# Starting block 0's expert gathers during group 0, with the sample scores and early stores moved off the gather ring's critical path

A Trainium2 kernel in raw Bass, reviewed for correctness before it was run.

## The reference

~~~python
import math, functools
import jax, jax.numpy as jnp
from jax import lax
import numpy as np
D_MODEL = 1024
BATCH = 1
SEQ = 1024
DEPTH = 1
DEC_BATCH = 8
DEC_SEQ = 4
PAST_LEN = 4096
PAGE_SIZE = 128
N_META = 16
POOL_WIDTH = D_MODEL // 2
POOL_WINDOWS = (2, 4, 8, 16)
POOL_GROUPS = len(POOL_WINDOWS)
POOL_GROUP_DIM = POOL_WIDTH // POOL_GROUPS
POOL_STATE = max(POOL_WINDOWS) - 1
HEAD_DIM = 64
N_HEADS = (D_MODEL // 2) // HEAD_DIM
N_KV_HEADS = 2
GROUP = N_HEADS // N_KV_HEADS
WINDOW = 128
ATTN_BLOCK = 128
ATTN_SCALE = HEAD_DIM ** -0.5
NUM_BUCKETS = 32
MAX_DISTANCE = 128
Q_DIM = N_HEADS * HEAD_DIM
KV_DIM = N_KV_HEADS * HEAD_DIM
OFF_Q = POOL_WIDTH
OFF_K = OFF_Q + Q_DIM
OFF_V = OFF_K + KV_DIM
OFF_GA = OFF_V + KV_DIM
OFF_GB = OFF_GA + D_MODEL
IN_DIM = OFF_GB + D_MODEL
PEER_HEADS = 8
N_KEYS = 128
N_EXPERTS = N_KEYS * N_KEYS
PEER_TOPK = 16
PEER_QDIM = 256
PEER_HALF = PEER_QDIM // 2
PEER_BLOCK = 128
ALPHA = (2 * DEPTH) ** 0.25
BETA = (8 * DEPTH) ** -0.25
LN_EPS = 1e-5
kernel_name = 'hybrid_pool_swa_peer_step'
def layer_norm(x, g, b):
    xf = x.astype(jnp.float32)
    mu = jnp.mean(xf, axis=-1, keepdims=True)
    var = jnp.mean(jnp.square(xf - mu), axis=-1, keepdims=True)
    return ((xf - mu) * lax.rsqrt(var + LN_EPS) * g + b).astype(x.dtype)
def rel_bucket(dist):
    n = jnp.maximum(dist, 0)
    max_exact = NUM_BUCKETS // 2
    large = max_exact + (jnp.log(jnp.maximum(n, max_exact).astype(jnp.float32) / max_exact)
                         / math.log(MAX_DISTANCE / max_exact)
                         * (NUM_BUCKETS - max_exact)).astype(jnp.int32)
    large = jnp.minimum(large, NUM_BUCKETS - 1)
    return jnp.where(n < max_exact, n, large)
def rel_bias(table, dist):
    b = table[rel_bucket(dist)].astype(jnp.float32)
    b = jnp.moveaxis(b, -1, 0)
    return b.reshape(N_KV_HEADS, GROUP, *dist.shape)
def sink_softmax(s, sink):
    sk = sink.astype(jnp.float32).reshape(N_KV_HEADS, GROUP, 1, 1)
    m = jnp.maximum(jnp.max(s, axis=-1, keepdims=True), sk)
    e = jnp.exp(s - m)
    return e / (jnp.sum(e, axis=-1, keepdims=True) + jnp.exp(sk - m))
def pool_mixer(p_new, p_prev, pos0, w_pool_mix, pool_scale):
    B, S, _ = p_new.shape
    ext = jnp.concatenate([p_prev, p_new], axis=1)
    cs = jnp.cumsum(ext.astype(jnp.float32), axis=1)
    cs = jnp.concatenate([jnp.zeros_like(cs[:, :1]), cs], axis=1)
    end = cs[:, POOL_STATE + 1:]
    pos = pos0 + jnp.arange(S)
    outs = []
    for g, w in enumerate(POOL_WINDOWS):
        sl = slice(g * POOL_GROUP_DIM, (g + 1) * POOL_GROUP_DIM)
        start = cs[:, POOL_STATE + 1 - w:POOL_STATE + 1 - w + S, sl]
        cnt = jnp.minimum(w, pos + 1).astype(jnp.float32)[None, :, None]
        outs.append((end[..., sl] - start) / cnt)
    pooled = jnp.stack(outs, axis=2) - p_new.reshape(B, S, POOL_GROUPS, POOL_GROUP_DIM).astype(jnp.float32)
    mixed = jnp.einsum('bsgc,gcd->bsgd', pooled.astype(p_new.dtype), w_pool_mix).reshape(B, S, POOL_WIDTH)
    return mixed * pool_scale, ext[:, -POOL_STATE:]
def swa_prompt(q, k, v, sink, rel_table):
    B, T = q.shape[:2]
    pad = (-T) % ATTN_BLOCK
    Tp = T + pad
    nb = Tp // ATTN_BLOCK
    padf = lambda a: jnp.pad(a, ((0, 0), (pad, 0), (0, 0), (0, 0)))
    qb = padf(q).reshape(B, nb, ATTN_BLOCK, N_KV_HEADS, GROUP, HEAD_DIM)
    kb = padf(k).reshape(B, nb, ATTN_BLOCK, N_KV_HEADS, HEAD_DIM)
    vb = padf(v).reshape(B, nb, ATTN_BLOCK, N_KV_HEADS, HEAD_DIM)
    shift = lambda a: jnp.concatenate([jnp.zeros_like(a[:, :1]), a[:, :-1]], axis=1)
    kk = jnp.concatenate([shift(kb), kb], axis=2)
    vv = jnp.concatenate([shift(vb), vb], axis=2)
    qi = jnp.arange(ATTN_BLOCK)[:, None]
    kj = jnp.arange(2 * ATTN_BLOCK)[None, :]
    dist = ATTN_BLOCK + qi - kj
    kpos = (jnp.arange(nb)[:, None] - 1) * ATTN_BLOCK + jnp.arange(2 * ATTN_BLOCK)[None, :] - pad
    mask = ((dist >= 0) & (dist < WINDOW))[None] & (kpos >= 0)[:, None, :]
    bias = rel_bias(rel_table, dist)
    s = jnp.einsum('bnqkgd,bnskd->bnkgqs', qb, kk).astype(jnp.float32) * ATTN_SCALE + bias
    s = jnp.where(mask[None, :, None, None], s, -jnp.inf)
    p = sink_softmax(s, sink)
    o = jnp.einsum('bnkgqs,bnskd->bnqkgd', p.astype(vv.dtype), vv).reshape(B, Tp, Q_DIM)[:, pad:]
    w = min(WINDOW, T)
    return o, k[:, -w:], v[:, -w:]
def swa_sample(q, k, v, ck, cv, sink, rel_table, pos0):
    B, S = q.shape[:2]
    W = ck.shape[1]
    kk = jnp.concatenate([ck, k], axis=1)
    vv = jnp.concatenate([cv, v], axis=1)
    qpos = pos0 + jnp.arange(S)
    kpos = jnp.concatenate([pos0 - W + jnp.arange(W), qpos])
    dist = qpos[:, None] - kpos[None, :]
    mask = (dist >= 0) & (dist < WINDOW)
    bias = rel_bias(rel_table, dist)
    qg = q.reshape(B, S, N_KV_HEADS, GROUP, HEAD_DIM)
    s = jnp.einsum('bqkgd,bskd->bkgqs', qg, kk).astype(jnp.float32) * ATTN_SCALE + bias
    s = jnp.where(mask, s, -jnp.inf)
    p = sink_softmax(s, sink)
    o = jnp.einsum('bkgqs,bskd->bqkgd', p.astype(vv.dtype), vv).reshape(B, S, Q_DIM)
    return o, kk[:, -W:], vv[:, -W:]
def peer(x, w_query, sub_keys, expert_u, expert_v):
    B, T, D = x.shape
    n = B * T
    pad = (-n) % PEER_BLOCK
    xt = jnp.pad(x.reshape(n, D), ((0, pad), (0, 0))).reshape(-1, PEER_BLOCK, D)
    def block(xb):
        q = (xb @ w_query).reshape(PEER_BLOCK, PEER_HEADS, 2, PEER_HALF)
        sc = jnp.einsum('thcd,hcnd->thcn', q, sub_keys).astype(jnp.float32)
        top_s, top_i = lax.top_k(sc, PEER_TOPK)
        cand = top_s[:, :, 0, :, None] + top_s[:, :, 1, None, :]
        cand_idx = top_i[:, :, 0, :, None] * N_KEYS + top_i[:, :, 1, None, :]
        best_s, best_j = lax.top_k(cand.reshape(PEER_BLOCK, PEER_HEADS, -1), PEER_TOPK)
        idx = jnp.take_along_axis(cand_idx.reshape(PEER_BLOCK, PEER_HEADS, -1), best_j, axis=-1)
        gate = jax.nn.softmax(best_s, axis=-1)
        u = jnp.take(expert_u, idx, axis=0)
        h = jax.nn.gelu(jnp.einsum('td,thkd->thk', xb, u).astype(jnp.float32), approximate=False)
        wgt = (gate * h).astype(xb.dtype)
        return jnp.einsum('thk,thkd->td', wgt, jnp.take(expert_v, idx, axis=0))
    y = lax.map(block, xt).reshape(-1, D)[:n]
    return y.reshape(B, T, D)
def layer_step(x, pool_prev, pos0, attn_fn, w_in, w_pool_mix, pool_scale, w_up_pool, w_up_attn,
               w_out, ln1_g, ln1_b, peer_w_query, peer_sub_keys, peer_u, peer_v, ln2_g, ln2_b):
    B, T, _ = x.shape
    z = x @ w_in
    p = z[..., :OFF_Q]
    q = z[..., OFF_Q:OFF_K].reshape(B, T, N_HEADS, HEAD_DIM)
    k = z[..., OFF_K:OFF_V].reshape(B, T, N_KV_HEADS, HEAD_DIM)
    v = z[..., OFF_V:OFF_GA].reshape(B, T, N_KV_HEADS, HEAD_DIM)
    g_pool = jax.nn.sigmoid(z[..., OFF_GA:OFF_GB])
    g_attn = jax.nn.sigmoid(z[..., OFF_GB:])
    pool_out, pool_state = pool_mixer(p, pool_prev, pos0, w_pool_mix, pool_scale)
    attn_out, k_state, v_state = attn_fn(q, k, v)
    m = g_pool * (pool_out @ w_up_pool) + g_attn * (attn_out @ w_up_attn)
    x = layer_norm(ALPHA * x + m @ w_out, ln1_g, ln1_b)
    x = layer_norm(ALPHA * x + peer(x, peer_w_query, peer_sub_keys, peer_u, peer_v), ln2_g, ln2_b)
    return x, k_state, v_state, pool_state
def setup_inputs(seed: int = 0) -> dict:
    key = jax.random.key(seed)
    ks = jax.random.split(key, 24)
    nrm = lambda k, shape, scale: jax.random.normal(k, shape, jnp.float32) * scale
    w_cache = min(WINDOW, PAST_LEN)
    return {
        'x_prompt': nrm(ks[0], (BATCH, SEQ, D_MODEL), 1.0),
        'x_sample': nrm(ks[1], (DEC_BATCH, DEC_SEQ, D_MODEL), 1.0),
        'cache_k': nrm(ks[2], (DEPTH, DEC_BATCH, w_cache, N_KV_HEADS, HEAD_DIM), 1.0),
        'cache_v': nrm(ks[3], (DEPTH, DEC_BATCH, w_cache, N_KV_HEADS, HEAD_DIM), 1.0),
        'state_pool': nrm(ks[4], (DEPTH, DEC_BATCH, POOL_STATE, POOL_WIDTH), 1.0),
        'meta_tokens': nrm(ks[5], (N_META, D_MODEL), 1.0),
        'rel_bias_table': nrm(ks[6], (NUM_BUCKETS, N_HEADS), 0.5),
        'w_in': nrm(ks[7], (DEPTH, D_MODEL, IN_DIM), D_MODEL ** -0.5),
        'w_pool_mix': nrm(ks[8], (DEPTH, POOL_GROUPS, POOL_GROUP_DIM, POOL_GROUP_DIM), POOL_GROUP_DIM ** -0.5),
        'pool_scale': 1.0 + nrm(ks[9], (DEPTH, POOL_WIDTH), 0.1),
        'attn_sinks': nrm(ks[10], (DEPTH, N_HEADS), 1.0),
        'w_up_pool': nrm(ks[11], (DEPTH, POOL_WIDTH, D_MODEL), POOL_WIDTH ** -0.5),
        'w_up_attn': nrm(ks[12], (DEPTH, Q_DIM, D_MODEL), Q_DIM ** -0.5),
        'w_out': nrm(ks[13], (DEPTH, D_MODEL, D_MODEL), BETA * D_MODEL ** -0.5),
        'ln1_g': 1.0 + nrm(ks[14], (DEPTH, D_MODEL), 0.02),
        'ln1_b': nrm(ks[15], (DEPTH, D_MODEL), 0.02),
        'peer_w_query': nrm(ks[16], (DEPTH, D_MODEL, PEER_HEADS * PEER_QDIM), D_MODEL ** -0.5),
        'peer_sub_keys': nrm(ks[17], (DEPTH, PEER_HEADS, 2, N_KEYS, PEER_HALF), PEER_HALF ** -0.5),
        'peer_u': nrm(ks[18], (DEPTH, N_EXPERTS, D_MODEL), D_MODEL ** -0.5),
        'peer_v': nrm(ks[19], (DEPTH, N_EXPERTS, D_MODEL), BETA),
        'ln2_g': 1.0 + nrm(ks[20], (DEPTH, D_MODEL), 0.02),
        'ln2_b': nrm(ks[21], (DEPTH, D_MODEL), 0.02),
    }
def reference(x_prompt, x_sample, cache_k, cache_v, state_pool, meta_tokens, rel_bias_table, w_in,
              w_pool_mix, pool_scale, attn_sinks, w_up_pool, w_up_attn, w_out, ln1_g, ln1_b,
              peer_w_query, peer_sub_keys, peer_u, peer_v, ln2_g, ln2_b):
    B = x_prompt.shape[0]
    meta = jnp.broadcast_to(meta_tokens.astype(x_prompt.dtype)[None], (B, N_META, D_MODEL))
    xp = jnp.concatenate([meta, x_prompt], axis=1)
    xs = x_sample
    kps, vps, sps, kss, vss, sss = [], [], [], [], [], []
    for l in range(DEPTH):
        lw = (w_in[l], w_pool_mix[l], pool_scale[l], w_up_pool[l], w_up_attn[l], w_out[l],
              ln1_g[l], ln1_b[l], peer_w_query[l], peer_sub_keys[l], peer_u[l], peer_v[l],
              ln2_g[l], ln2_b[l])
        attn_p = functools.partial(swa_prompt, sink=attn_sinks[l], rel_table=rel_bias_table)
        pool_zero = jnp.zeros((B, POOL_STATE, POOL_WIDTH), xp.dtype)
        xp, kp, vp, sp = layer_step(xp, pool_zero, 0, attn_p, *lw)
        attn_s = functools.partial(swa_sample, ck=cache_k[l], cv=cache_v[l], sink=attn_sinks[l],
                                   rel_table=rel_bias_table, pos0=PAST_LEN)
        xs, ksm, vsm, ssm = layer_step(xs, state_pool[l], PAST_LEN, attn_s, *lw)
        kps.append(kp); vps.append(vp); sps.append(sp)
        kss.append(ksm); vss.append(vsm); sss.append(ssm)
    return (xp[:, N_META:], xs, jnp.stack(kps), jnp.stack(vps), jnp.stack(sps),
            jnp.stack(kss), jnp.stack(vss), jnp.stack(sss))
_drawn_inputs = setup_inputs
def setup_inputs(seed=0):
    import zlib
    import numpy as np
    out = dict(_drawn_inputs(seed))
    spreads = {}
    factors = {'meta_tokens': 2.724, 'attn_sinks': 8.0, 'ln2_g': 2.948, 'ln2_b': 2.748}
    for name, (base, spread) in spreads.items():
        noise = np.random.default_rng([zlib.crc32(name.encode()), seed]).standard_normal(out[name].shape)
        drawn = base * np.exp(spread * noise) if base else spread * noise
        out[name] = __import__('jax').numpy.asarray(drawn.astype(out[name].dtype))
    for name, factor in factors.items():
        out[name] = (out[name] * factor).astype(out[name].dtype)
    return out
~~~

## The kernel before

This version passed the check below.

Parts that the change does not touch are left out, as marked.

~~~python
from contextlib import ExitStack
from functools import partial
import concourse.bass as bass
from concourse import mybir
F32 = mybir.dt.float32
I32 = mybir.dt.int32
U32 = mybir.dt.uint32
ALU = mybir.AluOpType
ACT = mybir.ActivationFunctionType
AX = mybir.AxisListType
P = 128
D = 1024
DC = D // P
GROUPS = 4
BLK = 2
GN = BLK * P
META = 16
SAMP = 32
SEQS = 8
DSEQ = 4
X0 = META + SAMP
COLS = X0 + GN
HD = 64
HPK = 4
WIN = 128
HIST = 16
PSTATE = 15
SCALE = HD ** -0.5
ALPHA = 2.0 ** 0.25
EPS = 1e-5
NEG = -1e30
HEADS = 8
TOPK = 16
SLOTS = HEADS * TOPK
RING = 8
BODY = 2 * RING
BATCH = 4
BODIES = SLOTS // BODY
PE_SLOTS = [k for k in range(BODY) if k % BATCH != BATCH - 1]
PE_TILES = RING - RING // BATCH
DVE_TILES = RING // BATCH
QUARTERS = P // SAMP
WR = 4
POS_K, POS_V, POS_IN, POS_UP, POS_OUT, POS_QRY, POS_END = 0, 1, 2, 26, 34, 42, 60
HOLES = (58, 59)
UNITS = POS_END - len(HOLES)
N_IN = POS_UP - POS_IN
N_UP = POS_OUT - POS_UP
N_OUT = POS_QRY - POS_OUT
N_QRY = HOLES[0] - POS_QRY
FIRST_OVER_B = 2048 // (SAMP + GN)
PROJ = 2 + N_IN
# ... lines 53 to 56 left out
LOADS = [loads_upto(POS_END - WR + s) for s in range(WR)]
def wait(eng, sem, value):
    if not isinstance(value, int) or value > 0:
        eng.wait_ge(sem, value)
def hold(eng, sem, value):
    eng.wait_ge(sem, value)
    eng.nop(nofuse=True)
# ... lines 64 to 70 left out
QUERY_STEPS = ((0, 1, -1, -2), (2, 3, -3, -4))
def layer_kernel(nc, xT, xT_extra, x_rows, xs_rows, w_a, w_q, uv, table, sinks, sink_rows, w_mix, pool_scale,
# ... lines 73 to 75 left out
    with ExitStack() as ctx:
        def sb(name, shape, dt=F32):
            return ctx.enter_context(nc.sbuf_tensor(name, shape, dt))
        def sem(name):
            return ctx.enter_context(nc.semaphore(name))
# ... lines 81 to 131 left out
        hw = sb("hw", [P, 2, BATCH])
        diag = sb("diag", [P, RING, P])
        ring = sb("ring", [P, RING, 2 * D])
        def early(tile, off, *dims):
            size = 1
            for d in dims:
                size *= d
            ap = ring[:, tile, off:off + size]
            if len(dims) == 2:
                return ap.rearrange("p (a b) -> p a b", a=dims[0])
            if len(dims) == 3:
                return ap.rearrange("p (a b c) -> p a b c", a=dims[0], b=dims[1])
            return ap
        kX = early(0, 0, SEQS, WIN + DSEQ)
        sPool = early(1, 0, 4, SEQS, PSTATE + DSEQ)
        sT1 = early(1, 640, SEQS, PSTATE + DSEQ)
        sT2 = early(1, 832, SEQS, PSTATE + DSEQ)
        sQ = early(1, 1024, 4, 32)
        sBias = early(2, 0, 2, 288)
        sS = early(2, 576, 2, 288)
        sPT = early(2, 1152, 2, 384)
        sV = early(1, 1152, P)
        vX = early(3, 0, SEQS, P)
        sMask = early(3, 1024, 2, 288)
        sSmall = early(3, 1600, 16)
        sSink = early(3, 1620, 2)
        flip = early(4, 0, P)
        onehot = early(4, 128, 384)
        lmask = early(4, 512, 384)
        line = early(4, 896, 384)
        tab = early(4, 1280, HEADS)
        sel = early(5, 0, HEADS, P)
        sScores = ring[0:SAMP, 6, :]
        def scores_of(b):
            return big[:, b * 2048:(b + 1) * 2048]
        gates = big[:, :].rearrange("p (a b) -> p a b", a=16)
        S = [att[:, 0:1024], att[:, 1024:2048]]
        PT = att[:, 2048:3072]
        t1 = att[:, 0:4 * (HIST + GN)].rearrange("p (a b) -> p a b", a=4)
        t2 = att[:, 4 * (HIST + GN):8 * (HIST + GN)].rearrange("p (a b) -> p a b", a=4)
        ln1g, ln1b = att[:, 0:1024], att[:, 1024:2048]
        pj = [ctx.enter_context(nc.psum_tensor(f"pj{n}", [P, 512], F32)) for n in range(2)]
        acc = ctx.enter_context(nc.psum_tensor("acc", [P, D], F32))
        wide = [ctx.enter_context(nc.psum_tensor(f"wide{n}", [P, D], F32)) for n in range(2)]
        consts = sem("consts")
# ... lines 177 to 186 left out
        unit_done = sem("unit_done")
        proj_evac = sem("proj_evac")
        gate_sig = sem("gate_sig")
        pool_ready = sem("pool_ready")
# ... lines 191 to 200 left out
        gmax_ready, gexp_done = sem("gmax_ready"), sem("gexp_done")
        cur_ready = [sem(f"cur_ready{n}") for n in range(BLK)]
        samp_scores, samp_got, samp_in = sem("samp_scores"), sem("samp_got"), sem("samp_in")
        x4_in = sem("x4_in")
        carried = sem("carried")
        idx_ready = sem("idx_ready")
        gathered = [sem(f"gathered{n}") for n in range(RING)]
        slot_free = sem("slot_free")
        vslot_free = sem("vslot_free")
        accv_ready = sem("accv_ready")
        dot_done, gelu_done, w_ready, diag_done = sem("dot_done"), sem("gelu_done"), sem("w_ready"), sem("diag_done")
        acc_done, acc_read = sem("acc_done"), sem("acc_read")
        ln2_var, ln2_std, y_ready = sem("ln2_var"), sem("ln2_std"), sem("y_ready")
        y_out = [sem(f"y_out{n}") for n in range(BLK)]
        ys_out = sem("ys_out")
        states_out = sem("states_out")
        early_out = sem("early_out")
        N_CONSTS = 9
        EARLY_STORES = 14
        def lo(g, width):
            return 0 if first(g) else width
        block = ctx.enter_context(nc.Block())
        @block.sync
        def _(sp):
            for dst, src in ((ident[:, :], ident_c), (iota[:, :], iota_c),
                             (sink[:, :], sinks.partition_broadcast(P)), (wmix[:, :, :], w_mix),
                             (pscale[:, :], pool_scale), (ln2g[:, :], ln2_g.partition_broadcast(P)),
                             (ln2b[:, :], ln2_b.partition_broadcast(P)), (flip, flip_c), (sel4[:, :], sel4_c)):
                sp.dma_start(dst, src).then_inc(consts, 16)
            def load_unit(g, pos, it=0):
                before, done = pos - WR, g * UNITS + it * WR
                if before < 0:
                    before, done = before + POS_END, done - UNITS
                    before -= WR if before in HOLES else 0
                if pos >= WR or not first(g):
                    wait(sp, unit_done, done + (ordinal(before) + 1))
                s = pos % WR
# ... lines 238 to 256 left out
            def load_rest(g):
                first_loop = WR + (POS_UP - WR) % WR
                for pos in range(WR, first_loop):
                    load_unit(g, pos)
                load_loop(g, first_loop, POS_UP - first_loop)
                for b in range(BLK):
                    wait(sp, cur_ready[b], g)
                    sp.dma_start(x1n[:, b, :],
                                 x_rows[bass.ds(g * BLK + b, 1)].rearrange("o p d -> (o p) d")).then_inc(xr_in, 16)
                load_loop(g, POS_UP, N_UP)
                wait(sp, o_ready, g * 4 + 4)
                wait(sp, s_pt, 2)
                sp.dma_start(ln1g, ln1_g.partition_broadcast(P)).then_inc(ln1_in, 16)
                sp.dma_start(ln1b, ln1_b.partition_broadcast(P)).then_inc(ln1_in, 16)
                load_loop(g, POS_OUT, N_OUT)
                if not first(g):
                    store_block(g, 0)
                load_loop(g, POS_QRY, N_QRY)
            def store_block(g, b):
                wait(sp, y_ready, (g - 1) * BLK + (b + 1))
                dst = y_prompt[bass.ds((g - 1) * BLK + b, 1)].rearrange("o p d -> (o p) d")
                sp.dma_start(dst, x1c[:, b, :]).then_inc(y_out[b], 16)
            for dst, src in ((onehot[0:32], onehot_c), (lmask[0:HEADS], linemask_c), (tab[0:32], table),
                             (sel[0:DSEQ], sel_c)):
                sp.dma_start(dst, src).then_inc(bias_in, 16)
            sp.wait_ge(line_sb, 1)
            sp.dma_start(line_scratch, line[0:HEADS]).then_inc(line_st, 16)
            sp.wait_ge(line_st, 16)
            window = bass.AP(line_scratch.tensor, 0, [[1, P], [384, HEADS], [1, 2 * P]])
            sp.dma_start(att[:, 0:2048].rearrange("p (h j) -> p h j", h=HEADS), window).then_inc(line_ld, 16)
            for s in range(SEQS):
                sp.dma_start(kX[:, s, 0:WIN], ckT[:, s, :]).then_inc(early_in, 16)
            sp.dma_start(vX, cv_rows).then_inc(early_in, 16)
            for c in range(4):
                sp.dma_start(sPool[:, c, :, 0:PSTATE], stT[:, c]).then_inc(early_in, 16)
            sp.dma_start(sMask, smask_c).then_inc(early_in, 16)
            sp.dma_start(sSink, sink_rows).then_inc(early_in, 16)
            sp.dma_start(x1s, xs_rows).then_inc(xs_in, 16)
            load_first(0)
            load_rest(0)
            sp.dma_start(v_sample[:, 0:WIN - DSEQ, :], cache_v[:, DSEQ:WIN, :]).then_inc(states_out, 16)
            sp.wait_ge(proj_evac, PROJ)
            sp.dma_start(k_sample, kX[:, :, DSEQ:DSEQ + WIN]).then_inc(early_out, 16)
            for s in range(SEQS):
                sp.dma_start(v_sample[s, WIN - DSEQ:WIN, :], sV[DSEQ * s:DSEQ * s + DSEQ]).then_inc(early_out, 16)
            for c in range(4):
                sp.dma_start(pool_sample[:, c], sPool[:, c, :, DSEQ:DSEQ + PSTATE]).then_inc(early_out, 16)
            sp.wait_ge(sc_evac, N_QRY)
            sp.dma_start(score_scratch, sScores).then_inc(early_out, 16)
            sp.wait_ge(x1_ready, BLK + 1)
            for q in range(1, QUARTERS):
                sp.dma_start(xs4[SAMP * q:SAMP * (q + 1), :], x1s).then_inc(x4_in, 16)
            load_first(1)
            with nc.sync.Fori(1, GROUPS - 1) as g:
                load_rest(g)
                load_first(g + 1)
                store_block(g, 1)
            load_rest(GROUPS - 1)
            store_block(GROUPS - 1, 1)
            sp.wait_ge(carried, GROUPS)
            sp.dma_start(k_prompt, kT[:, 0:P]).then_inc(states_out, 16)
            sp.dma_start(v_prompt, vR[:, 0, :]).then_inc(states_out, 16)
            sp.dma_start(pool_prompt, poolT[:, :, HIST - PSTATE:HIST]).then_inc(states_out, 16)
            sp.wait_ge(early_out, 16 * EARLY_STORES)
            sp.wait_ge(cur_ready[0], GROUPS)
            sp.dma_start(big[0:SAMP, 0:2048], score_scratch).then_inc(samp_scores, 16)
            sp.wait_ge(samp_got, 1)
            n = SLOTS // QUARTERS
            for q in range(QUARTERS):
                rows = slice(SAMP * q, SAMP * (q + 1))
                sp.dma_start(idx4[rows, :], idxn[0:SAMP, 0, n * q:n * (q + 1)]).then_inc(samp_in, 16)
                sp.dma_start(gate4[rows, :], gaten[0:SAMP, 0, n * q:n * (q + 1)]).then_inc(samp_in, 16)
            for b in range(BLK):
                store_block(GROUPS, b)
            sp.wait_ge(y_ready, GROUPS * BLK + 1)
            sp.dma_start(y_sample, x1s).then_inc(ys_out, 16)
            sp.wait_ge(states_out, 64)
            for b in range(BLK):
                sp.wait_ge(y_out[b], 16 * (GROUPS + b))
            sp.wait_ge(ys_out, 16)
        @block.gpsimd
        def _(pool):
            def gather_block(n, idx, bodies):
                with nc.gpsimd.Fori(0, bodies) as it:
                    for half in range(2):
                        nc.gpsimd.tensor_copy(idx8[half][:, :], idx[:, bass.ds(it * BODY + half * RING, RING)])\
                            .then_inc(idx_ready, 1)
                        hold(pool, idx_ready, n * (SLOTS // RING) + it * 2 + (half + 1))
                        for k in range(RING):
                            if k % BATCH < BATCH - 1:
                                hold(pool, slot_free, n * (BODIES * len(PE_SLOTS)) + it * len(PE_SLOTS)
                                     + (half * PE_TILES + k - k // BATCH + 1))
                            else:
                                hold(pool, vslot_free, n * (SLOTS // BATCH) + it * (BODY // BATCH)
                                     + (half * DVE_TILES + k // BATCH + 1))
                            pool.indirect_dma_start(
                                ring[:, k, :], None, uv,
                                bass.IndirectOffsetOnAxis(ap=idx8[half][:, k:k + 1], axis=0))\
                                .then_inc(gathered[k], 16)
            def gather_pair(g):
                for b in range(BLK):
                    hold(pool, cur_ready[b], g)
                    gather_block((g - 1) * BLK + b, idxc[:, b, :], BODIES)
            pool.wait_ge(early_out, 16 * EARLY_STORES)
            with nc.gpsimd.Fori(1, GROUPS) as g:
                gather_pair(g)
            gather_pair(GROUPS)
            pool.wait_ge(samp_in, 16 * 2 * QUARTERS)
            gather_block(GROUPS * BLK, idx4[:, :], BODIES // QUARTERS)
        @block.scalar
        def _(act):
            copy = ACT.Copy
            for n in range(2):
                act.wait_ge(bias_ps, n + 1)
                nc.scalar.activation(bias[:, 4 * n:4 * n + 4, :].rearrange("p h j -> p (h j)"), wide[n][:, :], copy)\
                    .then_inc(bias_sb, 1)
            def evac(g, n, src, dst, also=()):
                act.wait_ge(unit_done, g * UNITS + (n + 1))
                for s, d in also:
                    nc.scalar.activation(d, s, copy)
                nc.scalar.activation(dst, src, copy).then_inc(proj_evac, 1)
            def exps(g, i):
                act.wait_ge(max_ready, g * 4 + (i + 1))
# ... lines 380 to 383 left out
            def gate_units(g, units):
                for c in units:
                    if c == FIRST_OVER_B and not first(g):
                        act.wait_ge(cur_ready[1], g)
                    evac(g, 10 + c, pj[c % 2][:, META if first(g) else X0:COLS], gates[:, c, lo(g, SAMP):])
            def attention_output(g, i):
# ... lines 390 to 482 left out
            def gate_exp(gate, count):
                act.wait_ge(gmax_ready, count)
                nc.scalar.activation(gate, gate, ACT.Exp).then_inc(gexp_done, 1)
            def slots(n, it, half=None, eye=ident, width=P):
                for m in batches(half):
                    act.wait_ge(dot_done, n * SLOTS + it * BODY + BATCH * (m + 1))
                    nc.scalar.activation(hgelu[:, m % 2, :], hdot[:, m % 2, :], ACT.Gelu).then_inc(gelu_done, 1)
                    act.wait_ge(w_ready, n * (SLOTS // BATCH) + it * (BODY // BATCH) + (m + 1))
                    for j in range(BATCH - 1):
                        act.wait_ge(slot_free, n * (BODIES * len(PE_SLOTS)) + it * len(PE_SLOTS)
                                    + (m * (BATCH - 1) + j + 1))
                        nc.scalar.activation(diag[:, (m * BATCH + j) % RING, 0:width], eye[:, :], copy,
# ... lines 495 to 578 left out
        def _(pe):
            mm = nc.tensor.matmul
            def unit_in(g, pos, it=None):
                s = pos % WR
                v = g * (16 * LOADS[s]) + 16 * loads_upto(pos)
                pe.wait_ge(w_in_sem[s], v if it is None else v + it * 16)
                return wring[:, s, 0:D].rearrange("p (c n) -> p c n", c=DC)
            def chunk(g, pos, ps, c0, need=None, it=None):
                w = unit_in(g, pos, it)
                for c in range(DC):
                    m = mm(ps[:, c0:COLS], w[:, c, :], xm[:, c, c0:COLS], start=(c == 0), stop=(c == DC - 1))
                return m
            def position_bias():
                pe.wait_ge(bias_in, 4 * 16)
                mm(acc[0:HEADS, 0:384], tab[0:32], onehot[0:32], start=True, stop=True).then_inc(line_ps, 1)
                pe.wait_ge(consts, 16 * N_CONSTS)
                pe.wait_ge(line_ld, 16)
# ... lines 596 to 605 left out
            def attention_scores(g, i):
                b, kv = divmod(i, 2)
                rows = slice(HD * kv, HD * kv + HD)
                if i == 0:
                    pe.wait_ge(proj_evac, g * PROJ + 10)
                    wait(pe, sc_evac, g * N_QRY)
                else:
# ... lines 613 to 634 left out
            def gate_units(g, units):
                for c in units:
                    pe.wait_ge(proj_evac, g * PROJ + (10 + c - 1))
                    chunk(g, POS_IN + 8 + c, pj[c % 2], META if first(g) else X0).then_inc(unit_done, 1)
            def sample_attention():
# ... lines 640 to 653 left out
                for t in range(2):
# ... lines 655 to 657 left out
                    mm(wide[1][0:SAMP, t * 512 + 256:t * 512 + 384], sS[:, t, 256:288], ident[:, :],
                       is_transpose=True, start=True, stop=True).then_inc(s_pt, 1)
                pe.wait_ge(s_pt_evac, 2)
                for pair in range(4):
# ... lines 662 to 683 left out
            def units_pool(g, chunks):
                for n in chunks:
                    pe.wait_ge(proj_evac, g * PROJ + (n + 1))
                    chunk(g, POS_IN + n, pj[n % 2], lo(g, X0)).then_inc(unit_done, 1)
            def units_q(g, chunks):
                for n in range(4 + chunks[0], 4 + chunks[-1] + 1):
                    pe.wait_ge(proj_evac, g * PROJ + (n + 1))
                    chunk(g, POS_IN + n, pj[n % 2], META if first(g) else X0).then_inc(unit_done, 1)
            def mix(g):
                c0 = META if first(g) else X0
                pe.wait_ge(pool_ready, g + 1)
                pe.wait_ge(proj_evac, g * PROJ + PROJ)
                pe.wait_ge(pt_evac, g * 4 + 4)
                for c, ps in enumerate((pj[0], pj[1], wide[1][:, 0:512], wide[1][:, 512:1024])):
# ... lines 698 to 762 left out
            def open_block(n, x, width=P):
                pe.wait_ge(acc_read, n + 1)
                for c in range(2):
                    mm(acc[0:width, c * 512:(c + 1) * 512], zeros[:, 0:width], x[:, c * 512:(c + 1) * 512],
                       start=True, stop=False)
            def slots(n, it, half=None, width=P):
                for r, k in enumerate(PE_SLOTS):
                    if k // BATCH not in batches(half):
                        continue
                    (pe.wait_ge if width == P else partial(hold, pe))(
                        diag_done, n * (BODIES * len(PE_SLOTS)) + it * len(PE_SLOTS) + (r + 1))
                    for c in range(2):
                        m = mm(acc[0:width, c * 512:(c + 1) * 512], diag[:, k % RING, 0:width],
                               ring[:, k % RING, D + c * 512:D + (c + 1) * 512], start=False, stop=False)
                    m.then_inc(slot_free, 1)
            def close_block(n, eye=ident, width=P):
                pe.wait_ge(accv_ready, n + 1)
# ... lines 780 to 783 left out
            def rounds(g, body):
                peer = not first(g)
                if peer:
                    pe.wait_ge(cur_ready[0], g)
                    open_block((g - 1) * BLK, x1c[:, 0, :])
                body(0, 0, 0)
# ... lines 790 to 817 left out
                if peer:
                    close_block((g - 1) * BLK)
                ups(g, 1, 1)
                if peer:
                    pe.wait_ge(cur_ready[1], g)
                    open_block((g - 1) * BLK + 1, x1c[:, 1, :])
                for half in range(2):
                    body(1, 0, half)
                    outs(g, half)
                body(1, 1, 0)
                body(1, 1, 1)
                x1_transposes(g)
                with nc.tensor.Fori(0, N_QRY // WR) as it:
                    for half in range(2):
                        body(1, it + 2, half)
                        queries(g, it, half)
                for it in (6, 7):
                    body(1, it, 0)
                    body(1, it, 1)
                if peer:
                    close_block((g - 1) * BLK + 1)
            pe.wait_ge(built, 1)
            position_bias()
            pe.wait_ge(sbias_sb, 1)
            rounds(0, lambda b, it, half: None)
            pe.sem_inc(slot_free, PE_TILES)
            pe.sem_inc(acc_done, 1)
            with nc.tensor.Fori(1, GROUPS) as g:
                rounds(g, lambda b, it, half: slots((g - 1) * BLK + b, it, half))
            for b in range(BLK):
                n = (GROUPS - 1) * BLK + b
                pe.wait_ge(cur_ready[b], GROUPS)
                open_block(n, x1c[:, b, :])
                with nc.tensor.Fori(0, BODIES) as it:
                    slots(n, it)
                close_block(n)
            n = GROUPS * BLK
            pe.wait_ge(x4_in, 16 * (QUARTERS - 1))
            open_block(n, xs4[:, :], SAMP)
            with nc.tensor.Fori(0, BODIES // QUARTERS) as it:
                slots(n, it, width=SAMP)
            close_block(n, sel4, SAMP)
        @block.vector
        def _(dve):
            V = nc.vector
            def fence():
                dve.drain()
            def setup():
# ... lines 866 to 871 left out
                dve.wait_ge(early_in, 15 * 16)
                dve.wait_ge(sbias_ps, 1)
                for t in range(2):
                    for n in range(2):
                        V.tensor_tensor(sBias[:, t, n * WIN:(n + 1) * WIN], acc[:, 512:512 + WIN],
                                        sMask[:, t, n * WIN:(n + 1) * WIN], ALU.add)
                    m = V.tensor_tensor(sBias[:, t, 256:288].rearrange("p (s i) -> p s i", s=SEQS),
                                        acc[:, 512 + WIN:512 + WIN + DSEQ].unsqueeze(1).to_broadcast([P, SEQS, DSEQ]),
                                        sMask[:, t, 256:288].rearrange("p (s i) -> p s i", s=SEQS), ALU.add)
                m.then_inc(sbias_sb, 1)
            def pool_windows(g):
                dve.wait_ge(proj_evac, g * PROJ + 6)
                n = HIST + GN
                src, dst = poolT, t1
                for c in range(4):
                    w = 2 ** c
                    V.tensor_tensor(dst[:, c:, 2 * w - 1:n], src[:, c:, 2 * w - 1:n], src[:, c:, w - 1:n - w], ALU.add)
                    fence()
                    V.scalar_tensor_tensor(pooled[:, c, SAMP:], dst[:, c, HIST:n], 1.0 / (2 * w), poolT[:, c, HIST:n],
                                           ALU.mult, ALU.subtract)
                    src, dst = dst, (t2 if dst is t1 else t1)
                    fence()
                if first(g):
                    e = PSTATE + DSEQ
                    for c in range(4):
                        src, dst = sPool[:, c], sT1
                        for k in range(c + 1):
                            w = 2 ** k
# ... lines 900 to 902 left out
                            src, dst = dst, (sT2 if dst is sT1 else sT1)
                        V.scalar_tensor_tensor(pooled[:, c, 0:SAMP].rearrange("p (s i) -> p s i", s=SEQS),
                                               src[:, :, PSTATE:e], 1.0 / 2 ** (c + 1), sPool[:, c, :, PSTATE:e],
                                               ALU.mult, ALU.subtract)
                        fence()
                V.tensor_copy(poolT[:, :, 0:HIST], poolT[:, :, GN:GN + HIST]).then_inc(pool_ready, 1)
            def attention_pass(g, i):
# ... lines 910 to 913 left out
                if i >= 2:
                    dve.wait_ge(pt_ready, g * 4 + (i - 1))
                if first(g) and b == 0:
                    s4 = s.rearrange("p (h j) -> p h j", h=HPK)
                    r4 = wide[0][:, :].rearrange("p (h j) -> p h j", h=HPK)
# ... lines 919 to 976 left out
            def normalise(out, src, g_, b_, mom, st, var_sem, std_sem, count):
# ... lines 978 to 982 left out
                fence()
                V.tensor_scalar(mom[0:rows, 1:2], mom[0:rows, 1:2], EPS, None, ALU.add).then_inc(var_sem, 1)
                dve.wait_ge(std_sem, count)
                V.reciprocal(mom[0:rows, 3:4], mom[0:rows, 2:3])
# ... lines 987 to 992 left out
            def norm1(g, blocks):
# ... lines 994 to 996 left out
                for b in blocks:
# ... lines 998 to 1003 left out
                    normalise(x, x, ln1g, ln1b, moments, stats, ln1_var, ln1_std, nth(g, b)).then_inc(x1_ready, 1)
            def top16(top, idx, vals):
                sets = range(len(vals))
                for half in range(2):
# ... lines 1008 to 1018 left out
            def retrieve_heads(sc, rows, heads):
# ... lines 1020 to 1027 left out
                top16([bests[0:rows, h, :] for h in heads], [bestj[0:rows, h, :] for h in heads],
                      [sc[:, h * 256:(h + 1) * 256] for h in heads])
            def retrieve_indices(sc, rows, idx, heads):
                hs = slice(heads[0], heads[-1] + 1)
                ks = slice(heads[0] * TOPK, (heads[-1] + 1) * TOPK)
# ... lines 1033 to 1038 left out
                for c in range(2):
                    if c == 0:
                        V.tensor_scalar(jpart[0:rows, ks], flat, 4, None, ALU.logical_shift_right)
                    else:
                        V.tensor_scalar(jpart[0:rows, ks], flat, 15, None, ALU.bitwise_and)
                    fence()
                    V.tensor_copy(jf[0:rows, ks], jpart[0:rows, ks])
# ... lines 1046 to 1053 left out
                    fence()
                V.scalar_tensor_tensor(idx[:, ks], ipart[0:rows, 0, ks], float(P), ipart[0:rows, 1, ks],
                                       ALU.mult, ALU.add)
            def start_gates(rows, gate):
# ... lines 1058 to 1060 left out
                                ALU.subtract).then_inc(gmax_ready, 1)
            def end_gates(rows, gate, count):
                gate3 = gate.rearrange("p (h k) -> p h k", h=HEADS)
                dve.wait_ge(gexp_done, count)
                V.tensor_reduce(gsum[0:rows], gate3, AX.X, ALU.add)
                fence()
                V.reciprocal(gsum[0:rows], gsum[0:rows])
                fence()
                return V.tensor_tensor(gate3, gate3, gsum[0:rows].unsqueeze(2).to_broadcast([rows, HEADS, TOPK]),
                                       ALU.mult)
            def hand_over(g, b, idle):
                wait(dve, y_out[b], idle)
                V.tensor_copy(idxc[:, b, :], idxn[:, b, :])
                V.tensor_copy(gatec[:, b, :], gaten[:, b, :])
                V.tensor_copy(x1c[:, b, :], x1n[:, b, :]).then_inc(cur_ready[b], 1)
            def open_block(n, x, share):
                dve.wait_ge(acc_done, n + 1)
                V.tensor_scalar(acc_v[:, :], x, share, None, ALU.mult)
            def slots(n, it, x, gate, half=None, share=ALPHA):
                opens = isinstance(it, int) and it == 0 and half != 1
                def dots(m):
                    for j in range(BATCH):
                        k = m * BATCH + j
                        u = ring[:, k % RING, 0:D]
                        dve.wait_ge(gathered[k % RING], n * (16 * SLOTS // RING) + it * 32 + 16 * (k // RING + 1))
                        V.tensor_tensor_reduce(u, u, x, 1.0, 0.0, ALU.mult, ALU.add, hdot[:, m % 2, j:j + 1])\
                            .then_inc(dot_done, 1)
                def weigh(m):
                    tile = (m * BATCH + BATCH - 1) % RING
                    dve.wait_ge(gelu_done, n * (SLOTS // BATCH) + it * (BODY // BATCH) + (m + 1))
                    V.tensor_tensor(hw[:, m % 2, :], hgelu[:, m % 2, :],
                                    gate[:, bass.ds(it * BODY + m * BATCH, BATCH)], ALU.mult).then_inc(w_ready, 1)
                    fence()
                    V.scalar_tensor_tensor(acc_v[:, :], ring[:, tile, D:2 * D], hw[:, m % 2, BATCH - 1:BATCH],
                                           acc_v[:, :], ALU.mult, ALU.add).then_inc(vslot_free, 1)
                for m in batches(half):
                    dots(m)
                    if opens and m == 0:
                        open_block(n, x, share)
                    weigh(m)
            def close_block():
                dve.drain().then_inc(accv_ready, 1)
            def norm2(n, x):
                dve.wait_ge(acc_read, n + 2)
                normalise(x, x, ln2g, ln2b, moments2, stats2, ln2_var, ln2_std, n + 1).then_inc(y_ready, 1)
            def retrieve_b(step, g):
                sc, idx = scores_of(1), idxn[:, 1, :]
                if step in (0, 1, 3):
                    heads = {0: range(2, 4), 1: range(4, 6), 3: range(6, 8)}[step]
# ... lines 1110 to 1119 left out
            def rounds(g, body):
                peer = not first(g)
                sa, sb_ = scores_of(0), scores_of(1)
                for step in range(4):
                    body(0, step // 2, step % 2)
                    if peer:
                        retrieve_b(step, g)
                    if step == 2:
                        pool_windows(g)
                for i in range(4):
                    body(0, 2 + i, 0)
                    attention_pass(g, i)
                    body(0, 2 + i, 1)
                    if i == 0 and peer:
                        retrieve_b(5, g)
                if first(g):
# ... lines 1136 to 1145 left out
                if peer:
                    close_block()
                merge(g, range(4, 6))
                body(1, 0, 0)
                merge(g, range(6, 8))
                if peer:
                    norm2((g - 1) * BLK, x1c[:, 0, :])
                body(1, 0, 1)
                body(1, 1, 0)
                norm1(g, range(0, 1))
                body(1, 1, 1)
                norm1(g, range(1, BLK + first(g)))
                body(1, 2, 0)
                body(1, 2, 1)
                idx = idxn[:, 0, :]
                for step, heads in enumerate((range(0, 1), range(1, 2), range(2, 3), range(3, 4), range(4, 6),
                                              range(6, 7))):
                    body(1, 3 + step // 2, step % 2)
                    hold(dve, sc_evac, g * N_QRY + 2 * heads[-1] + 2)
                    retrieve_heads(sa, P, heads)
                    if step == 3:
                        retrieve_indices(sa, P, idx, range(0, 4))
                    if step == 5:
                        retrieve_indices(sa, P, idx, range(4, 6))
                body(1, 6, 0)
                hold(dve, sc_evac, g * N_QRY + N_QRY)
                retrieve_heads(sa, P, range(7, 8))
                start_gates(P, gaten[:, 0, :])
                body(1, 6, 1)
                retrieve_indices(sa, P, idx, range(6, 8))
                body(1, 7, 0)
                end_gates(P, gaten[:, 0, :], g * BLK + 1)
                fence()
                hand_over(g, 0, g * 16)
                retrieve_heads(sb_, P, range(0, 2))
                body(1, 7, 1)
                if peer:
                    close_block()
                    norm2((g - 1) * BLK + 1, x1c[:, 1, :])
            setup()
            dve.nop(nofuse=True).then_inc(up_read, 2)
            dve.nop(nofuse=True).then_inc(y_out[1], 16)
            dve.nop(nofuse=True).then_inc(vslot_free, DVE_TILES)
            rounds(0, lambda b, it, half: None)
            dve.drain().then_inc(acc_read, 1)
            with V.Fori(1, GROUPS) as g:
                rounds(g, lambda b, it, half: slots((g - 1) * BLK + b, it, x1c[:, b, :], gatec[:, b, :], half))
            n = (GROUPS - 1) * BLK
            x, gate = x1c[:, 0, :], gatec[:, 0, :]
            ss = scores_of(0)[0:SAMP]
            for step in range(2 * BODIES):
                slots(n, step // 2, x, gate, step % 2)
                if step < 6:
                    retrieve_b(step, GROUPS)
                elif step < 6 + HEADS:
                    if step == 6:
                        dve.wait_ge(samp_scores, 16)
                    retrieve_heads(ss, SAMP, range(step - 6, step - 5))
                    if step in (8, 10, 12):
                        retrieve_indices(ss, SAMP, idxn[0:SAMP, 0, :], range(step - 8, step - 6))
                    if step == 5 + HEADS:
                        start_gates(SAMP, gaten[0:SAMP, 0, :])
                elif step == 6 + HEADS:
                    retrieve_indices(ss, SAMP, idxn[0:SAMP, 0, :], range(6, 8))
                else:
                    end_gates(SAMP, gaten[0:SAMP, 0, :], GROUPS * BLK + 1).then_inc(samp_got, 1)
# ... lines 1212 to 1214 left out
            norm2(n, x)
            with V.Fori(1, BODIES) as it:
                slots(n + 1, it, xb, gate)
            close_block()
# ... lines 1219 to 1225 left out
def kernel(**inputs):
# ... lines 1227 to 1274 left out
    arrays = {
# ... lines 1276 to 1287 left out
        "sel4": np.tile(np.eye(SAMP, dtype=np.float32), (QUARTERS, 1)),
# ... lines 1289 to 1294 left out
    args = [nc.dram_tensor(k, v.shape, mybir.dt.from_np(v.dtype), kind="ExternalInput").ap() for k, v in data.items()]
    args.append(nc.dram_tensor("line_scratch", (HEADS, 384), F32, kind="Internal").ap())
    args.append(nc.dram_tensor("score_scratch", (SAMP, 2048), F32, kind="Internal").ap())
    args += [nc.dram_tensor("out_" + k, s, F32, kind="ExternalOutput").ap() for k, s in outs.items()]
# ... lines 1299 to 1308 left out
~~~

## The change

The change lets the Pool engine fetch the first eight expert rows of a block before the whole hand-over is done. In group 0 it does so as soon as head 0's indices exist. To free the ring that early, the sample scores move from ring tile 6 into `att`, the state stores move up to just before the query loads, and the ring credits are issued after the first layer norm. A `first_ready` semaphore announces the first eight indices, and `cur_ready` still guards the rest.

~~~diff
--- before.py
+++ after.py
@@ -160,9 +160,9 @@
         lmask = early(4, 512, 384)
         line = early(4, 896, 384)
         tab = early(4, 1280, HEADS)
         sel = early(5, 0, HEADS, P)
-        sScores = ring[0:SAMP, 6, :]
+        sScores = att[0:SAMP, 0:2048]
         def scores_of(b):
             return big[:, b * 2048:(b + 1) * 2048]
         gates = big[:, :].rearrange("p (a b) -> p a b", a=16)
         S = [att[:, 0:1024], att[:, 1024:2048]]
@@ -214,10 +214,12 @@
         y_out = [sem(f"y_out{n}") for n in range(BLK)]
         ys_out = sem("ys_out")
         states_out = sem("states_out")
         early_out = sem("early_out")
+        score_out = sem("score_out")
+        first_ready = [sem(f"first_ready{n}") for n in range(BLK)]
         N_CONSTS = 9
-        EARLY_STORES = 14
+        EARLY_STORES = 13
         def lo(g, width):
             return 0 if first(g) else width
         block = ctx.enter_context(nc.Block())
         @block.sync
@@ -268,11 +270,21 @@
                 wait(sp, s_pt, 2)
                 sp.dma_start(ln1g, ln1_g.partition_broadcast(P)).then_inc(ln1_in, 16)
                 sp.dma_start(ln1b, ln1_b.partition_broadcast(P)).then_inc(ln1_in, 16)
                 load_loop(g, POS_OUT, N_OUT)
-                if not first(g):
+                if first(g):
+                    store_states()
+                else:
                     store_block(g, 0)
                 load_loop(g, POS_QRY, N_QRY)
+            def store_states():
+                sp.dma_start(v_sample[:, 0:WIN - DSEQ, :], cache_v[:, DSEQ:WIN, :]).then_inc(states_out, 16)
+                sp.wait_ge(proj_evac, PROJ)
+                sp.dma_start(k_sample, kX[:, :, DSEQ:DSEQ + WIN]).then_inc(early_out, 16)
+                for s in range(SEQS):
+                    sp.dma_start(v_sample[s, WIN - DSEQ:WIN, :], sV[DSEQ * s:DSEQ * s + DSEQ]).then_inc(early_out, 16)
+                for c in range(4):
+                    sp.dma_start(pool_sample[:, c], sPool[:, c, :, DSEQ:DSEQ + PSTATE]).then_inc(early_out, 16)
             def store_block(g, b):
                 wait(sp, y_ready, (g - 1) * BLK + (b + 1))
                 dst = y_prompt[bass.ds((g - 1) * BLK + b, 1)].rearrange("o p d -> (o p) d")
                 sp.dma_start(dst, x1c[:, b, :]).then_inc(y_out[b], 16)
@@ -293,17 +305,10 @@
             sp.dma_start(sSink, sink_rows).then_inc(early_in, 16)
             sp.dma_start(x1s, xs_rows).then_inc(xs_in, 16)
             load_first(0)
             load_rest(0)
-            sp.dma_start(v_sample[:, 0:WIN - DSEQ, :], cache_v[:, DSEQ:WIN, :]).then_inc(states_out, 16)
-            sp.wait_ge(proj_evac, PROJ)
-            sp.dma_start(k_sample, kX[:, :, DSEQ:DSEQ + WIN]).then_inc(early_out, 16)
-            for s in range(SEQS):
-                sp.dma_start(v_sample[s, WIN - DSEQ:WIN, :], sV[DSEQ * s:DSEQ * s + DSEQ]).then_inc(early_out, 16)
-            for c in range(4):
-                sp.dma_start(pool_sample[:, c], sPool[:, c, :, DSEQ:DSEQ + PSTATE]).then_inc(early_out, 16)
             sp.wait_ge(sc_evac, N_QRY)
-            sp.dma_start(score_scratch, sScores).then_inc(early_out, 16)
+            sp.dma_start(score_scratch, sScores).then_inc(score_out, 16)
             sp.wait_ge(x1_ready, BLK + 1)
             for q in range(1, QUARTERS):
                 sp.dma_start(xs4[SAMP * q:SAMP * (q + 1), :], x1s).then_inc(x4_in, 16)
             load_first(1)
@@ -317,8 +322,9 @@
             sp.dma_start(k_prompt, kT[:, 0:P]).then_inc(states_out, 16)
             sp.dma_start(v_prompt, vR[:, 0, :]).then_inc(states_out, 16)
             sp.dma_start(pool_prompt, poolT[:, :, HIST - PSTATE:HIST]).then_inc(states_out, 16)
             sp.wait_ge(early_out, 16 * EARLY_STORES)
+            sp.wait_ge(score_out, 16)
             sp.wait_ge(cur_ready[0], GROUPS)
             sp.dma_start(big[0:SAMP, 0:2048], score_scratch).then_inc(samp_scores, 16)
             sp.wait_ge(samp_got, 1)
             n = SLOTS // QUARTERS
@@ -335,11 +341,13 @@
                 sp.wait_ge(y_out[b], 16 * (GROUPS + b))
             sp.wait_ge(ys_out, 16)
         @block.gpsimd
         def _(pool):
-            def gather_block(n, idx, bodies):
+            def gather_block(n, idx, bodies, ready=None):
                 with nc.gpsimd.Fori(0, bodies) as it:
                     for half in range(2):
+                        if ready and half == 1:
+                            hold(pool, *ready)
                         nc.gpsimd.tensor_copy(idx8[half][:, :], idx[:, bass.ds(it * BODY + half * RING, RING)])\
                             .then_inc(idx_ready, 1)
                         hold(pool, idx_ready, n * (SLOTS // RING) + it * 2 + (half + 1))
                         for k in range(RING):
@@ -354,10 +362,10 @@
                                 bass.IndirectOffsetOnAxis(ap=idx8[half][:, k:k + 1], axis=0))\
                                 .then_inc(gathered[k], 16)
             def gather_pair(g):
                 for b in range(BLK):
-                    hold(pool, cur_ready[b], g)
-                    gather_block((g - 1) * BLK + b, idxc[:, b, :], BODIES)
+                    hold(pool, first_ready[b], g)
+                    gather_block((g - 1) * BLK + b, idxc[:, b, :], BODIES, (cur_ready[b], g))
             pool.wait_ge(early_out, 16 * EARLY_STORES)
             with nc.gpsimd.Fori(1, GROUPS) as g:
                 gather_pair(g)
             gather_pair(GROUPS)
@@ -826,8 +834,10 @@
                     outs(g, half)
                 body(1, 1, 0)
                 body(1, 1, 1)
                 x1_transposes(g)
+                if first(g):
+                    pe.sem_inc(slot_free, PE_TILES)
                 with nc.tensor.Fori(0, N_QRY // WR) as it:
                     for half in range(2):
                         body(1, it + 2, half)
                         queries(g, it, half)
@@ -839,9 +849,8 @@
             pe.wait_ge(built, 1)
             position_bias()
             pe.wait_ge(sbias_sb, 1)
             rounds(0, lambda b, it, half: None)
-            pe.sem_inc(slot_free, PE_TILES)
             pe.sem_inc(acc_done, 1)
             with nc.tensor.Fori(1, GROUPS) as g:
                 rounds(g, lambda b, it, half: slots((g - 1) * BLK + b, it, half))
             for b in range(BLK):
@@ -880,8 +889,10 @@
                                         sMask[:, t, 256:288].rearrange("p (s i) -> p s i", s=SEQS), ALU.add)
                 m.then_inc(sbias_sb, 1)
             def pool_windows(g):
                 dve.wait_ge(proj_evac, g * PROJ + 6)
+                if not first(g):
+                    dve.wait_ge(score_out, 16)
                 n = HIST + GN
                 src, dst = poolT, t1
                 for c in range(4):
                     w = 2 ** c
@@ -1069,9 +1080,11 @@
                 return V.tensor_tensor(gate3, gate3, gsum[0:rows].unsqueeze(2).to_broadcast([rows, HEADS, TOPK]),
                                        ALU.mult)
             def hand_over(g, b, idle):
                 wait(dve, y_out[b], idle)
-                V.tensor_copy(idxc[:, b, :], idxn[:, b, :])
+                m = V.tensor_copy(idxc[:, b, :], idxn[:, b, :])
+                if b == 1 or not first(g):
+                    m.then_inc(first_ready[b], 1)
                 V.tensor_copy(gatec[:, b, :], gaten[:, b, :])
                 V.tensor_copy(x1c[:, b, :], x1n[:, b, :]).then_inc(cur_ready[b], 1)
             def open_block(n, x, share):
                 dve.wait_ge(acc_done, n + 1)
@@ -1154,16 +1167,22 @@
                 body(1, 1, 0)
                 norm1(g, range(0, 1))
                 body(1, 1, 1)
                 norm1(g, range(1, BLK + first(g)))
+                if first(g):
+                    dve.nop(nofuse=True).then_inc(vslot_free, DVE_TILES)
                 body(1, 2, 0)
                 body(1, 2, 1)
                 idx = idxn[:, 0, :]
                 for step, heads in enumerate((range(0, 1), range(1, 2), range(2, 3), range(3, 4), range(4, 6),
                                               range(6, 7))):
                     body(1, 3 + step // 2, step % 2)
                     hold(dve, sc_evac, g * N_QRY + 2 * heads[-1] + 2)
                     retrieve_heads(sa, P, heads)
+                    if step == 1 and first(g):
+                        retrieve_indices(sa, P, idx, range(0, 1))
+                        fence()
+                        V.tensor_copy(idxc[:, 0, 0:RING], idx[:, 0:RING]).then_inc(first_ready[0], 1)
                     if step == 3:
                         retrieve_indices(sa, P, idx, range(0, 4))
                     if step == 5:
                         retrieve_indices(sa, P, idx, range(4, 6))
@@ -1184,9 +1203,8 @@
                     norm2((g - 1) * BLK + 1, x1c[:, 1, :])
             setup()
             dve.nop(nofuse=True).then_inc(up_read, 2)
             dve.nop(nofuse=True).then_inc(y_out[1], 16)
-            dve.nop(nofuse=True).then_inc(vslot_free, DVE_TILES)
             rounds(0, lambda b, it, half: None)
             dve.drain().then_inc(acc_read, 1)
             with V.Fori(1, GROUPS) as g:
                 rounds(g, lambda b, it, half: slots((g - 1) * BLK + b, it, x1c[:, b, :], gatec[:, b, :], half))
~~~

## The check

The check is the build for the chip, then a run in the instruction-level simulator with its race detector on. The run must end, and the outputs must be finite and agree with the reference within bounds. The ways it can end:

A. it passes
B. a data race: two accesses to the same memory (SBUF, PSUM or DRAM) that nothing orders, a PSUM bank conflict among them
C. a semaphore race: a wait that different increments can meet, or an increment or clear that is not ordered with a wait and can change what the wait sees
D. deadlock or hang: instructions wait on each other for ever, whether the build finds the cycle, the simulator stops, or the run times out
E. NaN or inf turns up in an output or on the way
F. wrong values: finite, but they differ from the reference by more than the check allows
G. a read of memory that was never written or still holds another tile's data, or an access out of bounds
H. the build refuses the kernel: no space, an operand or instruction that the hardware rules do not allow, or a check of the builder such as low-precision accumulation
I. the chip stops the program with an error

## The review, before the run

**Ring tiles against early tiles.** `kX`, `sPool`, `sBias`, `vX`, `onehot` and `sel` live in tiles 0 to 5.
- Pool writes the ring only after `early_out` reaches 16·13. The stores number 1 + 8 + 4 = 13, so this is exact.
- It also needs `first_ready[0]`, which DVE raises after a drain and long after sample attention.
- The PE credit of 6 and the DVE credit of 2 match the first half-trip's waits of 1..6 and 1..2. PE issues its credit after `x1_transposes`, when the earlier matmuls have been evacuated. Safe.

**Sample scores in `att`.** This range aliases `ln1g`/`ln1b`, `S` and `t1`/`t2`.
- ACT should write it only once queries run. Those follow `x1_transposes`, so they follow the `x1_ready` increments attached to the last op that reads `ln1b`. The transposes' own waits are not shown.
- SP reads it after `sc_evac` reaches `N_QRY` and raises `score_out`.
- The next writer shown is `pool_windows(1)`, which now has `dve.wait_ge(score_out, 16)`. Later writers (attention passes, the next `ln1g` load after `o_ready`) follow from that. Safe.

**Moved stores.** SP waits `proj_evac` for PROJ = 26 before reading `kX`, `sV` and `sPool`. By then it has also passed `o_ready` and `s_pt`. The query loads come later, and nothing that the projections need is behind them, so there is no cycle. `states_out` still totals 64.

**`first_ready` counts.** `first_ready[0]` gets one increment in group 0's step 1, none from `hand_over(0, 0, …)`, then one for each of groups 1 to 3. That makes 4 against waits for 1..4. `first_ready[1]` gets one from every block 1 hand-over, also 4. Only DVE increments either one.

**Early index computation.** `retrieve_indices(sa, P, idx, range(0, 1))` runs after `sc_evac` ≥ 4 and after head 0's top-16. Step 3 recomputes heads 0 to 3. The shown lines write only scratch and `idx`, so this should be repeatable. The `fence()` covers the read of `idx`.

**`idxc[:, 0, 0:8]`, the least trusted place.** In group 0 DVE writes these eight columns twice.
- The first write is `V.tensor_copy(idxc[:, 0, 0:RING], idx[:, 0:RING]).then_inc(first_ready[0], 1)`.
- Pool then passes `hold(pool, first_ready[b], g)` and reads the columns at `it = 0, half = 0` through `nc.gpsimd.tensor_copy(idx8[half][:, :], idx[:, bass.ds(it * BODY + half * RING, RING)])`.
- The second write is in `hand_over(0, 0, 0)`: `m = V.tensor_copy(idxc[:, b, :], idxn[:, b, :])`. It covers all 128 columns, the published eight included.

For the second write to be ordered, DVE must have waited on something that follows Pool's read.
- `wait(dve, y_out[b], idle)` has `idle` = 0, so it emits nothing.
- Between step 1 and the hand-over, DVE waits on `sc_evac` and `gexp_done`, both from ACT. No shown ACT, PE or SP wait of group 0 depends on Pool.
- DVE's waits on `gathered` sit in `slots`, and in group 0 the body is `lambda b, it, half: None`.
- Pool's hold on `cur_ready[0]` comes at `half == 1`, after the read, and points from DVE to Pool.

So the read and the rewrite are unordered. If Pool is held up by `early_out`, they can overlap. The values should be equal, so the numbers would survive, but a race detector looks at ordering.

In groups 1 to 3 the same full-width copy is safe. By then DVE has waited for every `gathered` of the previous block in that slot, and each gather follows Pool's index copy. Copying only columns `RING:` in group 0, or a Pool-to-DVE semaphore, would close the gap.

**Numerics, shapes, build.** The partition range 0:32 is unchanged for the scores, and dtypes are unchanged. Nothing new is read unwritten: columns 8 and up of `idxc` are read only after `cur_ready`.

Chances: A 14%, B 76%, C 3%, D 2%, E 0.5%, F 2%, G 1%, H 1%, I 0.5%.

Forecast: B

## The result

The version failed with a data race.

~~~text
RaceCondition: Single-core race (core 0)
WRITE(idxc) without proper synchronization with prior op READ(idxc) which is Pool instruction #5, but this WRITE is only synchronized with Pool instructions through #4.
Prior Instruction I-859 :  PL TensorCopy out=[dt.int32@idx8_0_set:[[8, 128], [1, 8]]] in=[dt.int32@idxc_set:R[Pool_tmp_864][[256, 128], [1, 8]]]  update:S[idx_ready]++1
Current Instruction I-6814 : DVE TensorCopy out=[dt.int32@idxc_set:[[256, 128], [1, 128]]] in=[dt.int32@idxn_set:[[256, 128], [1, 128]]] 
~~~

## The repair

A later version passed the same check. Against the failing version:

~~~diff
--- before.py
+++ after.py
@@ -1075,21 +1075,22 @@
                 dve.wait_ge(gexp_done, count)
                 V.tensor_reduce(gsum[0:rows], gate3, AX.X, ALU.add)
                 fence()
                 V.reciprocal(gsum[0:rows], gsum[0:rows])
                 fence()
                 return V.tensor_tensor(gate3, gate3, gsum[0:rows].unsqueeze(2).to_broadcast([rows, HEADS, TOPK]),
                                        ALU.mult)
             def hand_over(g, b, idle):
                 wait(dve, y_out[b], idle)
-                m = V.tensor_copy(idxc[:, b, :], idxn[:, b, :])
-                if b == 1 or not first(g):
-                    m.then_inc(first_ready[b], 1)
+                if b == 0 and first(g):
+                    V.tensor_copy(idxc[:, b, RING:], idxn[:, b, RING:])
+                else:
+                    V.tensor_copy(idxc[:, b, :], idxn[:, b, :]).then_inc(first_ready[b], 1)
                 V.tensor_copy(gatec[:, b, :], gaten[:, b, :])
                 V.tensor_copy(x1c[:, b, :], x1n[:, b, :]).then_inc(cur_ready[b], 1)
             def open_block(n, x, share):
                 dve.wait_ge(acc_done, n + 1)
                 V.tensor_scalar(acc_v[:, :], x, share, None, ALU.mult)
             def slots(n, it, x, gate, half=None, share=ALPHA):
                 opens = isinstance(it, int) and it == 0 and half != 1
                 def dots(m):
                     for j in range(BATCH):
~~~

## Why

**The fault.** In group 0 the failing version writes the first eight columns of `idxc[:, 0, :]` twice, and publishes them after the first write.

In `rounds(0, …)` at step 1, DVE runs `V.tensor_copy(idxc[:, 0, 0:RING], idx[:, 0:RING]).then_inc(first_ready[0], 1)`. That raises `first_ready[0]` to 1. Pool, in `gather_pair(1)`, passes `hold(pool, first_ready[b], g)` with `g` = 1 once `early_out` is also met. On trip `it = 0`, `half = 0`, it copies `idx[:, bass.ds(it * BODY + half * RING, RING)]`, which is columns 0 to 7, into `idx8[0]`.

Later DVE reaches `hand_over(0, 0, …)` and runs `m = V.tensor_copy(idxc[:, b, :], idxn[:, b, :])`. This writes all 128 columns, so it covers columns 0 to 7 again.

**No edge from Pool to DVE.** `wait(dve, y_out[b], idle)` has `idle` = 0 and emits nothing. The DVE waits shown between the two writes are on `sc_evac` and `gexp_done`. Pool raises neither: its block, which is printed whole, raises `idx_ready` and `gathered` and no other semaphore. DVE's waits on `gathered` sit in `slots`, which group 0 does not run. Pool's hold on `cur_ready[0]` stands at `half == 1`, after the read, and orders Pool behind DVE rather than DVE behind Pool.

**How the message fits.** The prior op is Pool's eight-column copy of `idxc` into `idx8_0`. The current op is DVE's 128-column copy from `idxn` to `idxc`.

Only trip 0 can supply that read. A `half == 0` read on trip 1 would need trip 0's hold on `cur_ready[0]`, and that increment comes after the 128-column write in DVE's own order. The simulator therefore saw the read first and the write second, with nothing ordering the write behind the read.

The older version had no such pair. Pool held `cur_ready[b]` before its first read of the block, so the write always came first.

**What the repair does.** In the case `b == 0 and first(g)`, the copy becomes `V.tensor_copy(idxc[:, b, RING:], idxn[:, b, RING:])`. It writes columns 8 to 127, while Pool's early read takes columns 0 to 7. The ranges are disjoint, so no order between them is needed. Columns 8 onward are still read only after `cur_ready[0]`.

This removes the conflicting write and does not merely quiet the checker. In group 0, columns 0 to 7 now come only from the step 1 copy, and the later version passed, so those early indices are good enough for the output check.

The `else` branch changes nothing. "Not (`b == 0` and first)" is the same condition as the old `if b == 1 or not first(g)`, so `first_ready` gets the same increments from the same copies. The full-width copies for block 1 and for groups 1 to 3 remain, and they pass. In those groups DVE has already waited on `gathered` for the previous block in that slot, and every gather follows Pool's index copy.

**What stays open.** The message says DVE is synchronised with Pool "through #4". The text does not show which instructions those four are. The failing version stopped at the first report, so its output values are not known.

## On a chip

Probably only the checker objects: the second write should put the same eight indices back, since head 0's indices are recomputed from the same top-16 results, and Pool would read the same values before or after it. This rests on the code and on the repaired version passing with the early copy alone; neither version was run on a chip. The Trainium skill's architecture overview does call unsynchronised access to the same memory a real hazard, so the code could do harm if the two copies ever differed.

## The review in hindsight

The forecast and the place were both right. The deciding step was to ask, for the second write to `idxc[:, 0, 0:8]`, what DVE had waited on that follows Pool's read. The review then closed each candidate: `idle` = 0 emits no wait, neither `sc_evac` nor `gexp_done` comes from Pool, `gathered` is not waited on in group 0, and the `cur_ready[0]` hold points the other way.

It also kept equal values apart from order, with "a race detector looks at ordering". That is why it chose B rather than F or A. The fix it offered first, copying only columns `RING:` in group 0, is the repair that later passed.

The sentence "If Pool is held up by `early_out`, they can overlap" is true of an overlap in time, but the report did not need one. Pool's read came before the write in the simulated run and was still flagged, because nothing ordered the two.

## What to carry to other kernels

When a change publishes part of a buffer early, look for every later write that still covers the published part. For each one, check whether a wait orders it after the consumer's read, or whether it can be narrowed to the unpublished part because the early values are already final. Rewriting the same values does not satisfy a race detector. Check the first trip separately, because waits of zero and empty loop bodies can drop the edge that orders the later trips.
